# A change to a kernel

A Trainium2 kernel in Tile. Each change is traced through the code before it is run; then its result is given, and at the end why.

## The inputs

From the reference program:

~~~python
D_MODEL = 1024
BATCH = 1
SEQ = 512
DEPTH = 2
POOL_WIDTH = D_MODEL // 4
POOL_WINDOWS = (2, 4, 8, 16)
POOL_GROUPS = len(POOL_WINDOWS)
POOL_GROUP_DIM = POOL_WIDTH // POOL_GROUPS
CONV_WIDTH = D_MODEL // 4
CONV_K = 3
HEAD_DIM = 64
ATTN_HEADS = 8
ATTN_WIDTH = ATTN_HEADS * HEAD_DIM
ROPE_DIM = HEAD_DIM // 4
ROPE_THETA = 500000.0
MOBA_BLOCK = 256
MOBA_TOPK = 3
Q_CHUNK = 32
N_BRANCH = 3
IN_WIDTH = POOL_WIDTH + 3 * CONV_WIDTH + 3 * ATTN_WIDTH + N_BRANCH * D_MODEL
D_FF = -(-8 * D_MODEL // (3 * 256)) * 256
EPS = 1e-6
NEG = -1e30
POS_OFFSET_MAX = 1024
kernel_name = "hybrid_pool_conv_moba_adaln_block"
_drawn_inputs = setup_inputs
def setup_inputs(seed: int = 0) -> dict:
    key = jax.random.key(seed)
    ks = jax.random.split(key, 24)
    L = DEPTH
    def nrm(k, shape, fan_in, gain=1.0):
        return gain * fan_in ** -0.5 * jax.random.normal(k, shape, jnp.float32)
    def gain_init(k, shape):
        return 1.0 + 0.1 * jax.random.normal(k, shape, jnp.float32)
    x = jax.random.normal(ks[0], (BATCH, SEQ, D_MODEL), jnp.float32)
    c = jax.random.normal(ks[1], (BATCH, D_MODEL), jnp.float32)
    positions = (jnp.arange(SEQ, dtype=jnp.int32)[None, :]
                 + jax.random.randint(ks[2], (BATCH, 1), 0, POS_OFFSET_MAX, dtype=jnp.int32))
    return {
        "x": x,
        "c": c,
        "positions": positions,
        "norm1_w": gain_init(ks[3], (L, D_MODEL)),
        "norm2_w": gain_init(ks[4], (L, D_MODEL)),
        "w_ada": nrm(ks[5], (L, D_MODEL, 6 * D_MODEL), D_MODEL, 0.5),
        "b_ada": 0.02 * jax.random.normal(ks[6], (L, 6 * D_MODEL), jnp.float32),
        "w_in": nrm(ks[7], (L, D_MODEL, IN_WIDTH), D_MODEL),
        "pool_w": nrm(ks[8], (L, POOL_GROUPS, POOL_GROUP_DIM, POOL_GROUP_DIM), POOL_GROUP_DIM),
        "pool_scale": gain_init(ks[9], (L, POOL_WIDTH)),
        "conv_w": nrm(ks[10], (L, CONV_K, CONV_WIDTH), CONV_K),
        "q_norm_w": gain_init(ks[11], (L, HEAD_DIM)),
        "k_norm_w": gain_init(ks[12], (L, HEAD_DIM)),
        "p_pool": nrm(ks[13], (L, POOL_WIDTH, D_MODEL), POOL_WIDTH),
        "p_conv": nrm(ks[14], (L, CONV_WIDTH, D_MODEL), CONV_WIDTH),
        "p_attn": nrm(ks[15], (L, ATTN_WIDTH, D_MODEL), ATTN_WIDTH),
        "w_out": nrm(ks[16], (L, D_MODEL, D_MODEL), D_MODEL),
        "w_gate": nrm(ks[17], (L, D_MODEL, D_FF), D_MODEL),
        "w_up": nrm(ks[18], (L, D_MODEL, D_FF), D_MODEL),
        "w_down": nrm(ks[19], (L, D_FF, D_MODEL), D_FF),
    }
def setup_inputs(seed=0):
    import zlib
    import numpy as np
    out = dict(_drawn_inputs(seed))
    spreads = {}
    factors = {'q_norm_w': 8.0, 'k_norm_w': 8.0}
    for name, (base, spread) in spreads.items():
        noise = np.random.default_rng([zlib.crc32(name.encode()), seed]).standard_normal(out[name].shape)
        drawn = base * np.exp(spread * noise) if base else spread * noise
        out[name] = __import__('jax').numpy.asarray(drawn.astype(out[name].dtype))
    for name, factor in factors.items():
        out[name] = (out[name] * factor).astype(out[name].dtype)
    return out
~~~

## The kernel

This version passes the check below. Parts that the changes do not touch are left out, as marked.

~~~python
import math
from collections import deque
from contextlib import ExitStack, nullcontext
import numpy as np
import concourse.bass as bass
import concourse.tile as tile
from concourse import mybir
from concourse._compat import with_exitstack
from concourse.masks import make_identity
F32 = mybir.dt.float32
F32R = mybir.dt.float32r
BF16 = mybir.dt.bfloat16
I32 = mybir.dt.int32
AF = mybir.ActivationFunctionType
ALU = mybir.AluOpType
AX = mybir.AxisListType
PSUM = bass.MemoryType.PSUM
P = 128
D = 1024
S = 512
L = 2
KT = D // P
HEADS = 8
HD = 64
PAIRS = HEADS // 2
TT = S // P
ROPE = HD // 4
HALF = ROPE // 2
THETA = 500000.0
WINDOWS = (2, 4, 8, 16)
NWIN = max(WINDOWS)
BLOCK = 256
DFF = 2816
NF = DFF // P
EPS = 1e-6
NEG = -1e30
SCALE = 1.0 / math.sqrt(HD)
C_BLOCKS = 8
FH = NF // 2
FA = 3
PARTS = ((3, 1, 1), (0, 0, 3), (0, 0, 2), (0, 0, 3))
SUMS_AHEAD = 4
DOTS = (8, 8, 2, 0)
RAW, BIG = 3, 46
C_N1, C_N2, C_ADA, C_PS, C_CW = 0, 8, 16, 64, 66
C_QK = 72
NCOL = 74
SH1, SC1, G1, SH2, SC2, G2 = range(6)
TWO_PI = 2.0 * math.pi
# ... lines 50 to 52 left out
ROUND = 1.5 * 2.0**23
PI_SAFE = 3.1415925
WARM = 9
# ... lines 56 to 59 left out
def hybrid_trunk(ctx, tc, xT, ws, ada, cols, pool_w, qk_w, crow, pos, con, out):
    nc = tc.nc
    V, A, T = nc.vector, nc.scalar, nc.tensor
    const = ctx.enter_context(tc.tile_pool(name="const", bufs=1))
    big = ctx.enter_context(tc.tile_pool(name="big", bufs=BIG))
    wp = ctx.enter_context(tc.tile_pool(name="wp", bufs=4))
    work = ctx.enter_context(tc.tile_pool(name="work", bufs=2))
    small = ctx.enter_context(tc.tile_pool(name="small", bufs=4))
    psum = ctx.enter_context(tc.tile_pool(name="psum", bufs=4, space=PSUM))
    uid = [0]
    def nm(s):
        uid[0] += 1
        return f"{s}{uid[0]}"
    def bigt(dt=F32R):
        return big.tile([P, S], dt, tag="big", name=nm("big"))
    def tmp():
        return work.tile([P, S], F32, tag="tmp", name=nm("tmp"), bufs=5)
    def ps_mm():
        return psum.tile([P, S], F32, tag="mm", name=nm("mm"), bufs=4)
    def ps_pair():
        return psum.tile([P, 2, S], F32, tag="pair", name=nm("pair"), bufs=2)
    def w4(shape, dt=F32):
        return work.tile(shape, dt, tag="w4", name=nm("w4"), bufs=6)
    def sm(shape, dt=F32, tag="sm", bufs=8):
        return small.tile(shape, dt, tag=tag, name=nm(tag), bufs=bufs)
    f32 = lambda ap: ap.bitcast(F32)
    TICK = 4 * S
# ... lines 87 to 90 left out
    def run_bulk(amount):
        credit[0] = min(credit[0] + amount, 4.0)
        while bulk and credit[0] >= 0:
            cost, fn = bulk.popleft()
            credit[0] -= cost
            fn()
    def flush_bulk():
        while bulk:
            bulk.popleft()[1]()
    def tick():
        for f in list(fibers):
            f[0] -= 1
            if f[0] <= 0:
                n = next(f[1], None)
                if n is None:
                    fibers.remove(f)
                else:
                    f[0] = n
        run_bulk(bulk_rate[0])
    def drain():
        while fibers:
            tick()
    def matmul(*a, **k):
        tc.keep_in_program_order(T.matmul(*a, **k))
    def pin(ins):
        return tc.keep_in_program_order(ins)
    def transpose(*a):
        tc.keep_in_program_order(T.transpose(*a))
    def mm3(o, lhs, rhs, start, stop, main=True, **more):
        matmul(o, lhs[0], rhs[0], start=start, stop=False, **more)
        matmul(o, lhs[0], rhs[1], start=False, stop=False, **more)
        matmul(o, lhs[1], rhs[0], start=False, stop=stop, **more)
        if main:
            clock[0] += o.shape[-1]
            if clock[0] >= TICK:
                clock[0] -= TICK
                tick()
    def cut(pair, *ix):
        return pair[0][ix], pair[1][ix]
    def table(func, after):
        A.activation(sm([P, 1], tag="tab", bufs=1), after, func)
    blank = const.tile([P, 1], F32, name="blank")
    V.memset(blank, 0.0)
    table(AF.Silu, blank)
    x = [const.tile([P, S], F32, name=f"x{k}") for k in range(KT)]
    colt = const.tile([P, L, NCOL], F32, name="colt")
    cont = const.tile([P, con.shape[1]], F32, name="cont")
    qkw = const.tile([P, L, 2, ROPE], F32, name="qkw")
    post = const.tile([P, TT], I32, name="post")
    csil = const.tile([P, D], F32, name="csil")
# ... lines 141 to 146 left out
    INVC = [cont[:, 4:4 + NWIN], cont[:, 4 + NWIN:4 + 2 * NWIN]]
    FREQ = cont[:, 4 + 2 * NWIN:4 + 2 * NWIN + HALF]
    ident = const.tile([P, P], F32, name="ident")
    make_identity(nc, ident)
    ones_r = const.tile([P, P], F32R, name="ones")
    ones = f32(ones_r)
    nc.gpsimd.memset(ones, 1.0)
    mask = const.tile([P, P], F32, name="mask")
    nc.gpsimd.memset(mask, 0.0)
    nc.gpsimd.affine_select(out=mask, in_=mask, compare_op=ALU.is_ge, fill=NEG,
                            base=0, pattern=[[-1, P]], channel_multiplier=1)
    epst = const.tile([P, 1], F32, name="epst")
# ... lines 159 to 161 left out
    for blocks in _plan():
        for i, b in enumerate(blocks):
            place[b] = (off, len(blocks), i)
        off += len(blocks) * P * P
    def runs(l, blocks):
        i = 0
        while i < len(blocks):
            off, n, at = place[blocks[i]]
            j = i + 1
            while j < len(blocks) and place[blocks[j]] == (off, n, at + j - i):
                j += 1
            src = ws[l, off:off + n * P * P].rearrange("(p f) -> p f", p=P)
            yield i, j - i, src[:, at * P:(at + j - i) * P]
            i = j
    def fetch(tile, l, blocks):
        for i, n, src in runs(l, blocks):
            nc.sync.dma_start(tile[:, i:i + n].rearrange("p b n -> p (b n)"), src)
    HK = KT // 2
    class Sums:
        def __init__(self, l, m, j):
            self.l, self.m, self.j = l, m, j
        def blocks(self, kk, jj):
            return [(self.m, kk * HK + c, self.j + jj) for c in range(HK)]
        def source(self, kk, jj):
            (_, n, src), = runs(self.l, self.blocks(kk, jj))
            return src
        def begin(self):
            self.s12, self.s43 = w4([P, 2, HK * P]), w4([P, 2, HK * P])
            targets = ((self.s12[:, 0], (1, 1)), (self.s43[:, 1], (0, 0)))
            for dst, _ in targets:
                nc.gpsimd.dma_start(dst, self.source(0, 1))
            for dst, other in targets:
                nc.gpsimd.dma_start(dst, self.source(*other), accum_op=ALU.add)
        def first(self):
            raw = rawt()
            fetch(raw, self.l, self.blocks(0, 0) + self.blocks(1, 0))
            flat = raw.rearrange("p (g b) n -> p g (b n)", g=2)
            pin(V.tensor_add(self.s12[:, 1], self.s12[:, 0], flat[:, 0]))
            pin(V.tensor_add(self.s43[:, 0], self.s12[:, 1], flat[:, 1]))
            return split_w(raw, C_BLOCKS)
        def sums(self, which):
            t = (self.s12, self.s43)[which]
            return split_w(t.rearrange("p g (b n) -> p (g b) n", n=P), C_BLOCKS)
    class GateUp:
        SUBS = 7
        def __init__(self, l, j):
            self.l, self.pair = l, [Sums(l, m, j) for m in ("gate", "up")]
        def begin(self):
            for s in self.pair:
                s.begin()
        def load(self, sub):
            if sub < 2:
                return self.pair[sub].first()
            if sub < 6:
                return self.pair[sub % 2].sums(sub // 2 - 1)
            raw = rawt()
            fetch(raw, self.l, self.pair[0].blocks(1, 1) + self.pair[1].blocks(1, 1))
            return split_w(raw, C_BLOCKS)
    def feed_forward():
        column = lambda m, n: [(m, k, n) for k in range(KT)]
        j0 = 0
        for along, single, pairs in PARTS:
            if along:
                yield from ([(m, k, j0 + j) for m in ("gate", "up") for j in range(along)] for k in range(KT))
            j = j0 + along
            for _ in range(single):
                yield from (column("gate", j), column("up", j))
                j += 1
            for _ in range(pairs):
                yield j
                j += 2
            down = [("down", k, n) for n in range(KT) for k in range(j0, j)]
            yield from (down[i:i + C_BLOCKS] for i in range(0, len(down), C_BLOCKS))
            j0 = j
    items = []
    for l in range(L):
        first_part = [b for b in _plan() if b[0][0] not in ("gate", "up", "down")]
        for blocks in first_part + list(feed_forward()):
            if isinstance(blocks, int):
# ... lines 241 to 244 left out
    at = [0, 0]
    loaded = deque()
    hold, dots_after, last_split, scaled = [None], [None], [None], [None]
    def rawt():
        return wp.tile([P, C_BLOCKS, P], F32, tag="raw", name=nm("raw"), bufs=RAW)
    def split_w(raw, n):
        hi = wp.tile([P, C_BLOCKS, P], F32R, tag="whi", name=nm("whi"), bufs=5)
        A.activation(hi[:, :n], raw[:, :n], AF.Copy)
        lo = wp.tile([P, C_BLOCKS, P], F32R, tag="wlo", name=nm("wlo"), bufs=5)
        with tc.issue_after(hold[0].ins) if hold[0] is not None else nullcontext():
            ins = V.tensor_sub(lo[:, :n], raw[:, :n], f32(hi)[:, :n])
        pin(ins)
        return hi, lo
    split_after, last_hi = [None], [None]
    fetch_after = [None]
    def load_w():
        while at[1] < min(at[0] + 1 + SUMS_AHEAD, len(items)):
            sums, sub = items[at[1]]
            if sums is not None and sub == 0:
                sums.begin()
            at[1] += 1
        sums, what = items[at[0]]
        at[0] += 1
        if sums is not None:
            return sums.load(what)
        l, blocks = what
        raw = rawt()
        with tc.issue_after(fetch_after[0].ins) if fetch_after[0] is not None else nullcontext():
            fetch(raw, l, blocks)
        with tc.issue_after(split_after[0].ins) if split_after[0] is not None else nullcontext():
            return split_w(raw, len(blocks))
    ahead_now = [4]
    def next_w(ahead=None):
        ahead = ahead_now[0] if ahead is None else ahead
        while at[0] < len(items) and len(loaded) <= ahead:
            loaded.append(load_w())
        return loaded.popleft()
    def wblk(w, b):
        return w[0][:, b, :], w[1][:, b, :]
    def wrow(w, b0):
        return (w[0][:, b0:b0 + 4, :].rearrange("p b n -> p (b n)"),
                w[1][:, b0:b0 + 4, :].rearrange("p b n -> p (b n)"))
    mod = [const.tile([P, 6, KT], F32, name=f"mod{l}") for l in range(L)]
    amod = [[const.tile([P, KT], F32, name=f"am{l}{i}") for i in range(2)] for l in range(L)]
    def fold_scale(l, i, j0, j1):
        part = SC1 if i == 0 else SC2
        nw = colt[:, l, (C_N1 if i == 0 else C_N2) + j0:(C_N1 if i == 0 else C_N2) + j1]
        V.scalar_tensor_tensor(amod[l][i][:, j0:j1], mod[l][:, part, j0:j1], 1.0, nw,
                               op0=ALU.add, op1=ALU.mult)
    def ada_dot(aw, l, part, j):
        return V.scalar_tensor_tensor(aw, aw, 1.0, csil, op0=ALU.mult, op1=ALU.mult,
                                      accum_out=mod[l][:, part, j:j + 1])
    def issued_after(ins):
        return tc.issue_after(ins.ins) if ins is not None else nullcontext()
    def ada_first_load(j, after=None, parts=(SC1, SH1)):
        tiles = {}
        for part in parts:
            tiles[part] = w4([P, D])
            with issued_after(after):
                nc.sync.dma_start(tiles[part], ada[0, part, j])
        return tiles
    first_dots = {}
    abias = const.tile([P, KT], F32, name="abias")
    minus = const.tile([P, KT], F32, name="minus")
    def ada_first(j, tiles, part):
        first_dots[j, part] = pin(ada_dot(tiles[part], 0, part, j))
        m = mod[0][:, part, j:j + 1]
        if part == SC1:
            ins = A.activation(amod[0][0][:, j:j + 1], m, AF.Identity, scale=minus[:, j:j + 1],
                               bias=abias[:, j:j + 1])
        else:
            ins = A.activation(m, m, AF.Identity, bias=colt[:, 0, C_ADA + part * KT + j:C_ADA + part * KT + j + 1])
        if j == 0:
            pin(ins)
    def ada_step(l, part, j, early):
        aw = wp.tile([P, D], F32, tag="raw", name=nm("raw"), bufs=RAW) if early else w4([P, D])
        nc.sync.dma_start(aw, ada[l, part, j])
        with tc.issue_after(dots_after[0].ins) if dots_after[0] is not None else nullcontext():
            ins = ada_dot(aw, l, part, j)
        pin(ins)
    def ada_end(l, part):
        m = mod[l][:, part]
        V.tensor_add(m, m, colt[:, l, C_ADA + part * KT:C_ADA + (part + 1) * KT])
        if part in (SC1, SC2):
            fold_scale(l, 0 if part == SC1 else 1, 0, KT)
        if part == G1:
            V.tensor_scalar(m, m, 0.5, None, op0=ALU.mult)
    def ada_tasks(l, parts, early=False):
        out = []
        for part in parts:
            for j in range(KT):
                out.append((1.2, lambda part=part, j=j: ada_step(l, part, j, early)))
            out.append((0.2, lambda part=part: ada_end(l, part)))
        return out
    cosc = const.tile([P, TT, ROPE], F32, name="cosc")
    sins = const.tile([P, TT, ROPE], F32, name="sins")
    def rotary():
        posf = const.tile([P, TT], F32, name="posf")
        pin(V.tensor_copy(posf, post))
        ang = const.tile([P, TT, HALF], F32, name="ang")
        pin(V.tensor_mul(ang, posf.unsqueeze(2).to_broadcast([P, TT, HALF]),
                     FREQ.unsqueeze(1).to_broadcast([P, TT, HALF])))
        for which in range(2):
            y = sm([P, TT, HALF], tag="rope", bufs=4)
            pin(V.tensor_scalar(y, ang, 1.0 / TWO_PI, 0.25 * which, op0=ALU.mult, op1=ALU.add))
            pin(V.tensor_scalar(y, y, ROUND, ROUND, op0=ALU.add, op1=ALU.subtract))
            r = sm([P, TT, HALF], tag="rope", bufs=4)
            pin(V.scalar_tensor_tensor(r, y, -RED1, ang, op0=ALU.mult, op1=ALU.add))
            pin(V.scalar_tensor_tensor(r, y, -RED2, r, op0=ALU.mult, op1=ALU.add))
            pin(V.scalar_tensor_tensor(r, y, -RED3, r, op0=ALU.mult, op1=ALU.add))
            pin(V.tensor_scalar(r, r, 0.5 * math.pi * which, PI_SAFE, op0=ALU.add, op1=ALU.min))
            pin(V.tensor_scalar(r, r, -PI_SAFE, None, op0=ALU.max))
            dst = (sins, cosc)[which]
            pin(A.activation(dst[:, :, :HALF], r, AF.Sin))
            pin(V.tensor_copy(dst[:, :, HALF:], dst[:, :, :HALF]))
    class Norm:
        def __init__(self, one=False):
            self.one = one
            self.low = []
            self.acc = bigt(F32)
            self.last = bigt(F32)
            self.sums = [(bigt(), bigt()) for _ in range(1 if one else 2)]
            self.rstd = bigt(F32)
            self.hi = [bigt() for _ in range(KT)]
            self.lo = [bigt() for _ in range(KT)]
        def add(self, k, lo, hi):
            if k == 0:
                A.activation(self.acc[:, lo:hi], x[k][:, lo:hi], AF.Square)
            elif k < KT - 1:
                sq = tmp()
                A.activation(sq[:, lo:hi], x[k][:, lo:hi], AF.Square)
                V.tensor_add(self.acc[:, lo:hi], self.acc[:, lo:hi], sq[:, lo:hi])
                if k == KT - 2 and not self.one:
                    self.split(0, self.acc[:, lo:hi], lo, hi)
            elif self.one:
                c = slice(lo, hi)
                pin(V.tensor_mul(self.last[:, c], x[k][:, c], x[k][:, c]))
                pin(V.tensor_add(self.acc[:, c], self.acc[:, c], self.last[:, c]))
                self.split(0, self.acc[:, c], lo, hi)
            else:
                c = slice(lo, hi)
                A.activation(self.sums[1][0][:, c], x[k][:, c], AF.Square)
                pin(V.tensor_mul(self.last[:, c], x[k][:, c], x[k][:, c]))
                pin(V.tensor_sub(self.sums[1][1][:, c], self.last[:, c], f32(self.sums[1][0])[:, c]))
        def split(self, i, src, lo, hi):
            c = slice(lo, hi)
            A.activation(self.sums[i][0][:, c], src, AF.Copy)
            V.tensor_sub(self.sums[i][1][:, c], src, f32(self.sums[i][0])[:, c])
        def stat(self, lo, hi, bank):
            parts = [t for s in self.sums for t in s]
            for n, t in enumerate(parts):
                matmul(bank[:, lo:hi], ones_r, t[:, lo:hi], start=(n == 0), stop=(n == len(parts) - 1))
            self.newton(lo, hi, bank)
        def newton(self, lo, hi, bank):
            n = hi - lo
            ss = bank[:, lo:hi]
            y, t = tmp(), tmp()
            A.activation(y[:, :n], ss, AF.Abs_reciprocal_sqrt, bias=epst, scale=1.0 / D)
            V.scalar_tensor_tensor(t[:, :n], ss, D * EPS, y[:, :n], op0=ALU.add, op1=ALU.mult)
            V.scalar_tensor_tensor(t[:, :n], t[:, :n], -0.5 / D, y[:, :n], op0=ALU.mult, op1=ALU.mult)
            V.scalar_tensor_tensor(self.rstd[:, lo:hi], t[:, :n], 1.5, y[:, :n],
                                   op0=ALU.add, op1=ALU.mult)
            self.y = y
        def apply(self, l, i, k, lo, hi):
            a = amod[l][i][:, k:k + 1]
            sh = mod[l][:, SH1 if i == 0 else SH2, k:k + 1]
            t = tmp()
            behind = self.low[-2] if lo > 0 and k == 2 else None
            with tc.issue_after(behind.ins) if behind is not None else nullcontext():
                ins = V.scalar_tensor_tensor(t[:, lo:hi], x[k][:, lo:hi], a, self.rstd[:, lo:hi],
                                             op0=ALU.mult, op1=ALU.mult)
            if k == 0:
                scaled[0] = ins
            A.activation(self.hi[k][:, lo:hi], t[:, lo:hi], AF.Identity, bias=sh)
            ins = V.scalar_tensor_tensor(self.lo[k][:, lo:hi], t[:, lo:hi], sh,
                                         f32(self.hi[k])[:, lo:hi], op0=ALU.add, op1=ALU.subtract)
            self.low.append(ins)
            if i == 1:
                A.activation(self.h[k][:, lo:hi], t[:, lo:hi], AF.Identity, bias=sh)
            return ins
        def first_scaled(self, k):
            self.t = tmp()
            pin(V.scalar_tensor_tensor(self.t, x[k], amod[0][0][:, k:k + 1], self.rstd,
                                       op0=ALU.mult, op1=ALU.mult))
        def first_hi(self, k):
            last_hi[0] = A.activation(self.hi[k], self.t, AF.Identity, bias=mod[0][:, SH1, k:k + 1])
        def first_lo(self, k):
            pin(V.scalar_tensor_tensor(self.lo[k], self.t, mod[0][:, SH1, k:k + 1], f32(self.hi[k]),
                                       op0=ALU.add, op1=ALU.subtract))
        def k(self, k):
            return self.hi[k], self.lo[k]
    def split_from(src, scale=None):
        hi, lo = bigt(), bigt()
        if scale is None:
            A.activation(hi, src, AF.Copy)
            last_split[0] = V.tensor_sub(lo, src, f32(hi))
        else:
            A.activation(hi, src, AF.Copy, scale=scale)
            V.scalar_tensor_tensor(lo, src, scale, f32(hi), op0=ALU.mult, op1=ALU.subtract)
        return hi, lo
    def second(nrm, l, i, bank):
        hold[0] = None
        nrm.stat(BLOCK, S, bank)
        for k, lo, hi in HALVES[3:]:
            nrm.apply(l, i, k, lo, hi)
        loaded.append(load_w())
        for k, lo, hi in REST:
            nrm.apply(l, i, k, lo, hi)
    HALVES = [(k, h * BLOCK, (h + 1) * BLOCK) for h in range(2) for k in range(3)]
    REST = [(k, 0, S) for k in range(3, KT)]
    def rsqrt_small(ss, shape, n):
        v, y, t = sm(shape, tag="rq", bufs=3), sm(shape, tag="rq", bufs=3), sm(shape, tag="rq", bufs=3)
        V.tensor_scalar(v, ss, 1.0 / n, EPS, op0=ALU.mult, op1=ALU.add)
        yi = y.bitcast(I32)
        V.tensor_scalar(yi, v.bitcast(I32), 1, None, op0=ALU.arith_shift_right)
        V.tensor_scalar(yi, yi, -1.0, float(0x5F3759DF), op0=ALU.mult, op1=ALU.add)
        for _ in range(4):
            V.tensor_mul(t, v, y)
            V.scalar_tensor_tensor(t, t, -0.5, y, op0=ALU.mult, op1=ALU.mult)
            V.scalar_tensor_tensor(y, t, 1.5, y, op0=ALU.add, op1=ALU.mult)
        return y
    def qk_evac(which, qk, ss, t, src):
        A.activation(qk[t][:, which], src.rearrange("p (h d) -> p h d", d=HD), AF.Copy)
        sq = tmp()
        A.activation(sq, src, AF.Square)
        V.tensor_reduce(ss[:, t, which, :], sq.rearrange("p (h d) -> p h d", d=HD), axis=AX.X, op=ALU.add)
    def rope_tables(l):
        wc, wsn = sm([P, TT, 2, ROPE], tag="rtab", bufs=2), sm([P, TT, 2, ROPE], tag="rtab", bufs=2)
        for o, src in ((wc, cosc), (wsn, sins)):
            V.tensor_mul(o, src.unsqueeze(2).to_broadcast([P, TT, 2, ROPE]),
                         qkw[:, l].unsqueeze(1).to_broadcast([P, TT, 2, ROPE]))
        return wc, wsn
    def rope(qk, t, wc, wsn):
        shape = [P, 2, HEADS, ROPE]
        r = tmp()
        rot = r[:, :2 * P].rearrange("p (w h d) -> p w h d", h=HEADS, d=ROPE)
        crs = r[:, 2 * P:].rearrange("p (w h d) -> p w h d", h=HEADS, d=ROPE)
        q = qk[t][:, :, :, 0:ROPE]
        V.tensor_mul(rot, q, wc[:, t].unsqueeze(2).to_broadcast(shape))
        V.tensor_mul(crs, q, wsn[:, t].unsqueeze(2).to_broadcast(shape))
        V.tensor_sub(q[:, :, :, 0:HALF], rot[:, :, :, 0:HALF], crs[:, :, :, HALF:ROPE])
        V.tensor_add(q[:, :, :, HALF:ROPE], rot[:, :, :, HALF:ROPE], crs[:, :, :, 0:HALF])
    def to_features(l, qk, which, hp):
        pt = ps_mm()
        for t in range(TT):
            transpose(pt[:, t * P:(t + 1) * P],
                      qk[t][:, which, 2 * hp:2 * hp + 2, :].rearrange("p h d -> p (h d)"), ident)
        return split_from(pt, scale=colt[:, l, C_QK + which:C_QK + which + 1])
    GAP = (2, 3, 3, 3)
    WAIT = (2, 3, 3, 2)
    first_two, last_one = {}, {}
    def unit(hp, i, q, k, v, y, nrq, prq):
        w = P * (i + 1)
        def scores(o, i, n):
            for z, (qa, ka) in enumerate(((0, 0), (0, 1), (1, 0))):
                for a in range(2):
                    r = slice(a * HD, (a + 1) * HD)
                    matmul(o[:, a], q[qa][r, i * P:(i + 1) * P], k[ka][r, :n], start=(z == 0), stop=(z == 2))
        if i == 0:
            s = first_two[hp] = ps_pair()
            for u in range(2):
                scores(s[:, :, u * BLOCK:(u + 1) * BLOCK], u, BLOCK)
            diag = s.rearrange("p a (g c) -> p a g c", c=P)[:, :, 0:TT:TT - 1]
            V.tensor_add(diag, diag, mask.unsqueeze(1).unsqueeze(1).to_broadcast([P, 2, 2, P]))
        elif i == 1:
            s = first_two.pop(hp)[:, :, BLOCK:]
        elif i == 2:
            s, last_one[hp] = ps_pair(), ps_pair()
            for u, o in ((2, s), (3, last_one[hp])):
                scores(o[:, :, :(u + 1) * P], u, (u + 1) * P)
        else:
            s = last_one.pop(hp)
        cell = lambda: sm([P, 2], tag="asm", bufs=16)
        nsc, sc = nrq[:, i, 2 * hp:2 * hp + 2], prq[:, i, 2 * hp:2 * hp + 2]
        m, nb, den = cell(), cell(), cell()
        pr = [tmp() for _ in range(2)]
        if w <= BLOCK:
            V.tensor_reduce(m, s[:, :, :w], axis=AX.X, op=ALU.max)
            V.tensor_mul(nb, m, nsc)
            for a in range(2):
                A.activation(pr[a][:, :w], s[:, a, :w], AF.Exp, bias=nb[:, a:a + 1],
                             scale=sc[:, a:a + 1], accum_out=den[:, a:a + 1])
        else:
            past, own, diag = s[:, :, :BLOCK], s[:, :, BLOCK:w], s[:, :, i * P:w]
            gs, under, mp, nbp, d2 = cell(), cell(), cell(), cell(), cell()
            V.tensor_reduce(gs, past, axis=AX.X, op=ALU.add)
            V.tensor_reduce(mp, past, axis=AX.X, op=ALU.max)
            V.tensor_mul(under, gs, sc)
            V.tensor_scalar(under, under, NEG * BLOCK * SCALE, None, op0=ALU.is_lt)
            V.tensor_add(diag, diag, mask.unsqueeze(1).to_broadcast([P, 2, P]))
            V.scalar_tensor_tensor(mp, under, NEG, mp, op0=ALU.mult, op1=ALU.add)
            V.tensor_reduce(m, own, axis=AX.X, op=ALU.max)
            V.tensor_max(m, m, mp)
            V.tensor_mul(nb, m, nsc)
            V.scalar_tensor_tensor(nbp, under, NEG, nb, op0=ALU.mult, op1=ALU.add)
            if i == TT - 1:
                yield 1
            for a in range(2):
                A.activation(pr[a][:, BLOCK:w], own[:, a], AF.Exp, bias=nb[:, a:a + 1],
                             scale=sc[:, a:a + 1], accum_out=den[:, a:a + 1])
            for a in range(2):
                A.activation(pr[a][:, :BLOCK], past[:, a], AF.Exp, bias=nbp[:, a:a + 1],
                             scale=sc[:, a:a + 1], accum_out=d2[:, a:a + 1])
            V.tensor_add(den, den, d2)
        V.reciprocal(den, den)
        for a in range(2):
            V.tensor_scalar(pr[a][:, :w], pr[a][:, :w], den[:, a:a + 1], None, op0=ALU.mult)
        yield WAIT[i]
        pt = [None] * 2
        for aa in ([0, 1],) if i < 2 else ([0], [1]):
            n = len(aa)
            tp = ps_mm().rearrange("p (j a q) -> p j a q", a=n, q=P)[:, :i + 1]
            for a in aa:
                for j in range(i + 1):
                    transpose(tp[:, j, a - aa[0], :], pr[a][:, j * P:(j + 1) * P], ident)
            both = w4([P, i + 1, n, 2, P], F32R)
            A.activation(both[:, :, :, 0], tp, AF.Copy)
            V.tensor_sub(both[:, :, :, 1], tp, f32(both)[:, :, :, 0])
            for a in aa:
                pt[a] = both[:, :, a - aa[0]]
        yield 2
        po = (s[:, 0] if i >= 2 else ps_mm()).rearrange("p (a h q) -> p a h q", a=2, h=2)
        for a in range(2):
            for j in range(i + 1):
                matmul(po[:, a].rearrange("p h q -> p (h q)"), v[hp // 2][j][:, hp % 2 * 2 + a].rearrange("p h d -> p (h d)"),
                       pt[a][:, j].rearrange("p h q -> p (h q)"), start=(j == 0), stop=(j == i))
        c = slice(i * P, (i + 1) * P)
        t = tmp()
        part, total = t[:HD, :2 * P].rearrange("p (a q) -> p a q", a=2), t[:, 2 * P:3 * P]
        A.activation(part, po[HD:, :, 0], AF.Copy)
        V.tensor_add(part, part, po[:HD, :, 1])
        for a in range(2):
            V.tensor_add(total[a * HD:(a + 1) * HD], part[:, a], po[:HD, a, 0])
        if i == 1:
            yield 1
        A.activation(y[0][:, c], total, AF.Copy)
        V.tensor_sub(y[1][:, c], total, f32(y[0])[:, c])
    def start(gen):
        n = next(gen, None)
        if n is not None:
            fibers.append([n, gen])
    def attention(l, qk, v, nrq, prq, y_attn):
        for hp in range(PAIRS):
            q = to_features(l, qk, 0, hp)
            yield 1
            k = to_features(l, qk, 1, hp)
            y = bigt(), bigt()
            y_attn.append(y)
            yield 2
            for i in range(TT):
                start(unit(hp, i, q, k, v, y, nrq, prq))
                if i < TT - 1:
                    yield GAP[i]
            yield 1
    scratch = ps_pair()
    norm = Norm()
    rows = [ps_mm(), ps_mm()]
    for i in range(WARM):
        if i == 5:
            transpose(scratch[:, 0, :KT], c8, ident[:KT, :KT])
            A.activation(ccol, scratch[:, 0, :KT], AF.Silu)
            table(AF.Abs_reciprocal_sqrt, ccol[:, 0:1])
        if i == 6:
            for j in range(KT):
                transpose(rows[j // 4][:, j % 4 * P:(j % 4 + 1) * P], ccol[:, j:j + 1].to_broadcast([P, P]), ident)
        matmul(scratch[:, 1, :P], ones, ones, start=True, stop=True)
    first = [ada_first_load(0, None, (SC1,))]
    step = []
    pin(V.tensor_scalar(minus, colt[:, 0, C_N1:C_N1 + KT], -1.0, None, op0=ALU.mult))
    pin(V.scalar_tensor_tensor(abias, colt[:, 0, C_ADA + SC1 * KT:C_ADA + (SC1 + 1) * KT], 1.0,
                               minus, op0=ALU.add, op1=ALU.mult))
    sq = [bigt(F32) for _ in range(KT)]
    for k in range(KT):
        if k == 0 or (k % 2 == 1 and k < KT - 1):
            step.append(pin(V.tensor_mul(sq[k], x[k], x[k])))
        else:
            if k in (2, 4):
                h = k // 2 - 1
                pin(A.activation(csil[:, h * S:(h + 1) * S], rows[h], AF.Copy))
            pin(A.activation(sq[k], x[k], AF.Square))
        if k % 2 == 1:
            step.append(pin(V.tensor_add(sq[k], sq[k - 1], sq[k])))
            matmul(scratch[:, 0], ones, sq[k], start=(k == 1), stop=(k == KT - 1))
    first[0].update(ada_first_load(0, step[3], (SH1,)))
    idle = ps_mm()
    for _ in range(WARM2):
        matmul(idle[:, :P], ones, ones, start=True, stop=True)
    y, y2, t = bigt(F32), bigt(F32), bigt(F32)
    A.activation(y, scratch[:, 0], AF.Abs_reciprocal_sqrt, bias=epst, scale=1.0 / D)
    split_after[0] = A.activation(y2, y, AF.Square, scale=(0.5 / D) ** 0.5)
    ada_first(0, first[0], SC1)
    ada_first(0, first[0], SH1)
    pin(V.scalar_tensor_tensor(t, scratch[:, 0], D * EPS, y2, op0=ALU.add, op1=ALU.mult))
    pin(V.scalar_tensor_tensor(norm.rstd, t, 1.5, y, op0=ALU.subtract, op1=ALU.mult))
    norm.first_scaled(0)
    norm.first_hi(0)
    fetch_after[0] = step[4]
    loaded.append(load_w())
    split_after[0] = last_hi[0]
# ... lines 644 to 658 left out
    for l in range(L):
        col = lambda c, n=1: colt[:, l, c:c + n]
        pair_a, pair_b = ps_pair(), scratch
        q_ps = [ps_mm(), pair_a[:, 0], pair_a[:, 1], pair_b[:, 0]]
        f_ps = [ps_mm(), ps_mm(), ps_mm()]
        held = {}
        for n, (k, lo, hi) in enumerate([(k, 0, S) for k in range(KT)] if l == 0 else HALVES + REST):
            if l == 0:
                if k + 3 < KT:
# ... lines 668 to 676 left out
                if k + 2 < KT:
                    norm.first_lo(k + 2)
            if k not in held:
                held[k] = next_w(0 if l == 0 else (2, 1)[n] if n < 2 else None)
            if l > 0 and n == 3:
                bulk.extend(later)
                bulk_rate[0] = 0.75
            w = held[k]
            h = norm.k(k)
            for t in range(lo // P, hi // P):
                if (l > 0, n, t) == (True, 1, 1):
                    second(norm, l, 0, bank)
                mm3(q_ps[t], cut(h, slice(None), slice(t * P, (t + 1) * P)), wrow(w, 0), k == 0, k == KT - 1)
            for z in range(3):
                mm3(f_ps[z][:, lo:hi], wblk(w, 4 + z), cut(h, slice(None), slice(lo, hi)),
                    k == 0 and lo == 0, k == KT - 1)
        del held
        qk = [w4([P, 2, HEADS, HD]) for _ in range(TT)]
        ss = sm([P, TT, 2, HEADS], tag="ssq", bufs=1)
        for t in range(TT):
            qk_evac(0, qk, ss, t, q_ps[t])
        def feature_tile(o, w):
            for k in range(KT):
                mm3(o, wblk(w, k), norm.k(k), k == 0, k == KT - 1)
        def wide():
            pr = ps_pair()
            groups = [ps_mm(), ps_mm(), pr[:, 0], pr[:, 1]]
            for c in range(4):
                w = next_w()
                order = [(kk, t) for kk in range(2) for t in range(TT)]
                for kk, t in sorted(order, key=lambda o: o[1]) if c == 3 else order:
                    k = 2 * c + kk
                    mm3(groups[t], cut(norm.k(k), slice(None), slice(t * P, (t + 1) * P)),
                        wrow(w, 4 * kk), k == 0, k == KT - 1)
            return groups
        pw = {}
        def pool_weights():
            pwr = tmp()[:, :2 * P].rearrange("p (g n) -> p g n", n=P)
            nc.gpsimd.memset(pwr, 0.0)
            for g in range(4):
                r = slice((g % 2) * HD, (g % 2 + 1) * HD)
                nc.sync.dma_start(pwr[r, g // 2, r], pool_w[l, g])
            pw["h"] = work.tile([P, 2, P], F32R, tag="pwh", name=nm("pwh"), bufs=1)
            pw["l"] = work.tile([P, 2, P], F32R, tag="pwl", name=nm("pwl"), bufs=1)
            pin(A.activation(pw["h"], pwr, AF.Copy))
            pin(V.tensor_sub(pw["l"], pwr, f32(pw["h"])))
        pooled = {}
        def pool_chain(j, src):
# ... lines 725 to 727 left out
            def step(shift):
                a_, b_ = cur[0], bigt(F32)
                V.tensor_copy(b_[:, :shift], a_[:, :shift])
                if (j, shift) in ((0, 2), (1, 8)):
                    V.scalar_tensor_tensor(b_[:, shift:], a_[:, :S - shift], M4 if j == 0 else M16,
                                           a_[:, shift:], op0=ALU.mult, op1=ALU.add)
                else:
                    V.tensor_add(b_[:, shift:], a_[:, :S - shift], a_[:, shift:])
                cur[0] = b_
            def finish():
                s_, po = cur[0], tmp()
                V.scalar_tensor_tensor(po[:, NWIN:], s_[:, NWIN:], INV[:, j:j + 1], u[:, NWIN:],
                                       op0=ALU.mult, op1=ALU.subtract)
                V.tensor_mul(po[:, :NWIN], s_[:, :NWIN], INVC[j])
                V.tensor_sub(po[:, :NWIN], po[:, :NWIN], u[:, :NWIN])
                pooled[j] = split_from(po)
            for shift in ((1, 2) if j == 0 else (1, 2, 4, 8)):
                bulk.append((0.6, lambda shift=shift: step(shift)))
            bulk.append((1.5, finish))
        cv = {}
        def conv_chain(j, z):
            def go():
                c = bigt(F32)
                cv[j] = c
                A.activation(c, z, AF.Copy, scale=col(C_CW + 2 * 2 + j))
                for shift, w in ((1, C_CW + 2), (2, C_CW)):
                    V.scalar_tensor_tensor(c[:, shift:], z[:, :S - shift], col(w + j), c[:, shift:],
                                           op0=ALU.mult, op1=ALU.add)
            bulk.append((1.3, go))
# ... lines 757 to 765 left out
        for j in range(2):
            if j == 1:
                pu = ps_mm()
                feature_tile(pu, next_w())
                uc[1] = bigt(F32)
                A.activation(uc[1], pu, AF.Copy)
            pc = ps_mm()
            feature_tile(pc, next_w())
            flush_bulk()
# ... lines 775 to 781 left out
        k_ps = wide()
        for t in range(TT):
            qk_evac(1, qk, ss, t, k_ps[t])
        flush_bulk()
        y_pool, y_conv = [], []
        wc, wsn = rope_tables(l)
        rs = []
        nrq, prq = sm([P, TT, HEADS], tag="nrq", bufs=2), sm([P, TT, HEADS], tag="nrq", bufs=2)
        def rstds():
            y = rsqrt_small(ss, [P, TT, 2, HEADS], HD)
            rs.append(y)
            V.tensor_scalar(nrq, y[:, :, 0], -SCALE, None, op0=ALU.mult)
            V.tensor_scalar(prq, y[:, :, 0], SCALE, None, op0=ALU.mult)
        def scale_k(t):
            V.tensor_mul(qk[t][:, 1], qk[t][:, 1], rs[0][:, t, 1].unsqueeze(2).to_broadcast([P, HEADS, HD]))
        bulk.append((1.6, rstds))
        for t in range(TT):
            bulk.append((1.5, lambda t=t: (scale_k(t), rope(qk, t, wc, wsn))))
        bulk.extend(gains[4:])
        v_ps = wide()
        v = [[bigt().rearrange("p (n h d) -> p n h d", n=4, h=2) for _ in range(TT)] for _ in range(2)]
        for t in range(TT):
            for half in range(2):
                src = v_ps[t][:, half * BLOCK:(half + 1) * BLOCK].rearrange("p (n d) -> p n d", d=HD)
                o = v[half][t]
                A.activation(o[:, :, 0], src, AF.Copy)
                V.tensor_sub(o[:, :, 1], src, f32(o)[:, :, 0])
        flush_bulk()
        m01, y_attn = [], []
        fibers.append([3, attention(l, qk, v, nrq, prq, y_attn)])
        for j in range(2):
            pb = ps_mm()
            feature_tile(pb, next_w())
            V.tensor_mul(cv[j], pb, cv[j])
            y_conv.append(split_from(cv[j]))
            pp = ps_mm()
            mm3(pp, (pw["h"][:, j, :], pw["l"][:, j, :]), pooled[j], True, True)
            y_pool.append(split_from(pp, scale=col(C_PS + j)))
# ... lines 820 to 823 left out
        def gate():
            g = ps_mm()
            feature_tile(g, next_w())
            sg = bigt(F32)
            A.activation(sg, g, AF.Tanh, scale=0.5)
            return sg
        def gated(sg, branch):
            V.scalar_tensor_tensor(sg, sg, 1.0, branch, op0=ALU.add, op1=ALU.mult)
        pcw = None
        for j in range(KT):
# ... lines 834 to 836 left out
            b0 = 4 * (j % 2)
            p1, p2 = ps_mm(), ps_mm()
            for z in range(2):
                mm3(p1, wblk(pcw, b0 + z), y_pool[z], z == 0, z == 1)
# ... lines 841 to 849 left out
        for step, j in GATE2:
# ... lines 851 to 855 left out
            if j % 2 == 0:
                aw_ = next_w()
            p1 = ps_mm()
            for z in range(PAIRS):
                mm3(p1, wblk(aw_, 4 * (j % 2) + z), y_attn[z], z == 0, z == PAIRS - 1)
            t = sg2.pop(j)
            gated(t, p1)
            V.tensor_add(t, t, m01[j])
            merged.append(split_from(t))
        flush_bulk()
        def residual(k, src, lo, hi, part):
            V.scalar_tensor_tensor(x[k][:, lo:hi], src, mod[l][:, part, k:k + 1], x[k][:, lo:hi],
                                   op0=ALU.mult, op1=ALU.add)
        def tail(src_of, wblk_of, part, nk, nrm, last, lead=None, halved=2):
            for n in range(KT - halved):
                if n == KT - halved - 1:
                    flush_bulk()
                o = ps_mm()
                for k in range(nk):
                    mm3(o, wblk_of(n, k), src_of(k), k == 0, k == nk - 1)
                residual(n, o, 0, S, part)
                if nrm is not None:
                    nrm.add(n, 0, S)
                if last:
                    nc.sync.dma_start(out[n * P:(n + 1) * P, :], x[n])
            for h in range(2):
                c = slice(h * BLOCK, (h + 1) * BLOCK)
                for n in range(KT - halved, KT):
                    o = ps_mm()
                    for k in range(nk):
                        if nrm is not None and (h, n, k) == ((1, KT - 2, nk // 2) if halved == 2
                                                             else (1, KT - halved + 1, 2)):
                            lead[0]()
                        mm3(o[:, :BLOCK], wblk_of(n, k), cut(src_of(k), slice(None), c), k == 0, k == nk - 1)
                    wait = hold[0] is not None and halved == 2 and (h, n) == (1, KT - halved)
                    with tc.issue_after(scaled[0].ins) if wait else nullcontext():
                        residual(n, o[:, :BLOCK], h * BLOCK, (h + 1) * BLOCK, part)
                    if nrm is not None:
                        nrm.add(n, h * BLOCK, (h + 1) * BLOCK)
                        if (h, n) == (1, KT - 2 if halved == 2 else KT - halved + 1):
# ... lines 896 to 898 left out
        class Blocks:
            def __init__(self, per, few=2):
                self.per, self.few, self.w = per, few, {}
            def __call__(self, n, k):
                b = n * self.per + k
                c = b // C_BLOCKS
                if c not in self.w:
                    self.w[c] = next_w(2 if n >= KT - self.few else None)
                return wblk(self.w[c], b % C_BLOCKS)
        def lead(nrm, ll, i, bank):
            def go():
                nrm.stat(0, BLOCK, bank)
                rest(slice(0, 1))
            def rest(which=slice(1, 3)):
                for k, lo, hi in HALVES[which]:
                    hold[0] = nrm.apply(ll, i, k, lo, hi)
            return go, rest
# ... lines 916 to 920 left out
        table(AF.Abs_reciprocal_sqrt, t[:, 0:1])
        bank = ps_pair()[:, 0]
        tail(lambda k: merged[k], Blocks(KT), G1, KT, n2, False, lead(n2, l, 1, bank))
        norm = n2
        pair_a = ps_pair()
        f_ps = [ps_mm(), ps_mm(), pair_a[:, 0], pair_a[:, 1], ps_mm(), ps_mm()]
        def glu(g, u):
            t = tmp()
            A.activation(t, g, AF.Silu)
            V.tensor_mul(t, u, t)
            act.append(split_from(t))
        forms = []
        def make_forms(c):
# ... lines 934 to 941 left out
            (a, al), (b, bl) = split_from(one), split_from(two)
            first, later = slice(0, BLOCK), slice(BLOCK, S)
            k1, k2 = norm.k(c), norm.k(HK + c)
            forms.append({"B11": cut(k1, slice(None), first), "B21": cut(k2, slice(None), first),
                          "B22": cut(k2, slice(None), later),
                          "T3": (a[:, first], al[:, first]), "R1": (a[:, later], al[:, later]),
                          "-V": (b[:, first], bl[:, first]), "T4": (b[:, later], bl[:, later])})
        def group(o, w, g, name, start):
            for c in range(HK):
                mm3(o, wblk(w, 4 * g + c), forms[c][name], start and c == 0, c == HK - 1,
                    skip_group_check=not start)
        def glu_pair(last):
            both = range(2)
            e = [ps_pair()[:, 0, :BLOCK] for _ in both]
            a, c = [None] * 2, [None] * 2
            one, two = [None] * 2, [None] * 2
            w = [next_w() for _ in both]
            for z in both:
                group(e[z], w[z], 1, "B21", True)
            for z in both:
                a[z], one[z] = ps_mm()[:, :BLOCK], tmp()
                group(a[z], w[z], 0, "B11", True)
                C11 = one[z][:, :BLOCK]
                A.activation(C11, a[z], AF.Copy)
                V.tensor_add(C11, C11, e[z])
            w = [next_w() for _ in both]
            for z in both:
                c[z], two[z] = ps_mm()[:, :BLOCK], tmp()
                group(c[z], w[z], 0, "R1", True)
                A.activation(two[z][:, BLOCK:], c[z], AF.Copy)
            for z in both:
                group(a[z], w[z], 1, "-V", False)
                A.activation(one[z][:, BLOCK:], a[z], AF.Copy)
            w = [next_w(2 if last else None) for _ in both]
            for z in both:
                group(c[z], w[z], 0, "B22", False)
                C12 = one[z][:, BLOCK:]
                V.tensor_add(C12, C12, c[z])
            for z in both:
                group(a[z], w[z], 1, "T3", False)
                m22 = two[z][:, BLOCK:]
# ... lines 983 to 985 left out
            w = next_w(2 if last else None)
            for z in both:
                group(a[z], w, z, "T4", False)
            (g1, u1), (g2, u2) = one, two
# ... lines 990 to 1057 left out
def _blocks(w):
    k, n = w.shape
    return w.reshape(k // P, P, n // P, P).transpose(0, 2, 1, 3)
# ... lines 1061 to 1086 left out
def _stream(**w):
    w = {m: _blocks(v) for m, v in w.items()}
    return np.concatenate([np.stack([w[m][k, n] for m, k, n in chunk], axis=1).reshape(-1)
                           for chunk in _plan()])
def _columns(v):
    return np.asarray(v).reshape(-1, P).T
def _constants():
    con = np.zeros((P, 4 + 2 * NWIN + HALF), np.float32)
    for j in range(2):
        for p in range(P):
            w = WINDOWS[2 * j + p // HD]
            con[p, j] = 1.0 / w
            con[p, 4 + j * NWIN:4 + (j + 1) * NWIN] = 1.0 / np.minimum(np.arange(NWIN) + 1, w)
    con[:, 2] = np.arange(P) >= HD
    con[:, 3] = np.arange(P) >= HD
    con[:, 4 + 2 * NWIN:] = np.float32(THETA) ** (-np.arange(0, ROPE, 2, dtype=np.float32) / ROPE)
    return con
def _qk_columns(w):
    v = np.concatenate([np.ones(ROPE, np.float32), w[ROPE:]])
    return np.concatenate([v, v])[:, None]
# ... lines 1107 to 1123 left out
def kernel(**inputs):
    import concourse.bacc as bacc
    from concourse.bass_utils import run_bass_kernel_spmd
    arrays = _layout({k: np.asarray(v) for k, v in inputs.items()})
    nc = bacc.Bacc("TRN2", target_bir_lowering=False, num_devices=1)
    args = {k: nc.dram_tensor(f"in_{k}", v.shape, mybir.dt.from_np(v.dtype), kind="ExternalInput").ap()
            for k, v in arrays.items()}
    out = nc.dram_tensor("out_0", (D, S), F32, kind="ExternalOutput").ap()
    with tile.TileContext(nc) as tc:
        hybrid_trunk(tc, out=out, **args)
    r = run_bass_kernel_spmd(nc, [{f"in_{k}": v for k, v in arrays.items()}], core_ids=[0])
    return np.ascontiguousarray(r.results[0]["out_0"].T).reshape(1, S, D)
~~~

## The check

Each version is built for the chip and then run in the instruction-level simulator with its race detector on. The run must end, and the outputs must be finite and agree with the reference within bounds. A version can fail by a data race, a semaphore race, a deadlock, NaN or inf, wrong values, a read of memory that it has not written, or a refusal by the build. The simulator fills memory that was never written with NaN and refuses most reads of bytes that still belong to an earlier tile. Tile gives a tile its slot at its first write; tiles of one tag take their slots in the order in which the code first writes them, while other ready work may be reordered; a deadlock over slots is found when the kernel is built.

## Change 1, to the kernel above

~~~diff
--- before.py
+++ after.py
@@ -490,30 +490,38 @@
             transpose(pt[:, t * P:(t + 1) * P],
                       qk[t][:, which, 2 * hp:2 * hp + 2, :].rearrange("p h d -> p (h d)"), ident)
         return split_from(pt, scale=colt[:, l, C_QK + which:C_QK + which + 1])
-    GAP = (2, 3, 3, 3)
+    ORDER = (1, 0, 2, 3)
+    GAP = (2, 2, 2, 3)
     WAIT = (2, 3, 3, 2)
-    first_two, last_one = {}, {}
+    banks = {}
+    def all_scores(hp, q, k):
+        far, near, short = ps_pair(), ps_pair(), ps_mm().rearrange("p (a n) -> p a n", a=2)
+        place_of = {0: near[:, :, 3 * P:], 1: short, 2: near[:, :, :3 * P], 3: far}
+        streams = []
+        for a, order in enumerate(((1, 0, 2, 3), (2, 1, 0, 3))):
+            r = slice(a * HD, (a + 1) * HD)
+            streams.append(deque((place_of[i][:, a], q[qa][r, i * P:(i + 1) * P], k[ka][r, :(i + 1) * P], z)
+                                 for i in order for z, (qa, ka) in enumerate(((0, 0), (0, 1), (1, 0)))))
+        done = [0, 0]
+        while any(streams):
+            a = 0 if not streams[1] or (streams[0] and done[0] <= done[1]) else 1
+            o, lhs, rhs, z = streams[a].popleft()
+            matmul(o, lhs, rhs, start=(z == 0), stop=(z == 2))
+            done[a] += o.shape[-1]
+        for i in range(TT):
+            banks[hp, i] = near if i == 2 else place_of[i]
+        banks[hp] = near
     def unit(hp, i, q, k, v, y, nrq, prq):
         w = P * (i + 1)
-        def scores(o, i, n):
-            for z, (qa, ka) in enumerate(((0, 0), (0, 1), (1, 0))):
-                for a in range(2):
-                    r = slice(a * HD, (a + 1) * HD)
-                    matmul(o[:, a], q[qa][r, i * P:(i + 1) * P], k[ka][r, :n], start=(z == 0), stop=(z == 2))
+        if i == ORDER[0]:
+            all_scores(hp, q, k)
+        s = banks.pop((hp, i))
         if i == 0:
-            s = first_two[hp] = ps_pair()
-            for u in range(2):
-                scores(s[:, :, u * BLOCK:(u + 1) * BLOCK], u, BLOCK)
-            diag = s.rearrange("p a (g c) -> p a g c", c=P)[:, :, 0:TT:TT - 1]
-            V.tensor_add(diag, diag, mask.unsqueeze(1).unsqueeze(1).to_broadcast([P, 2, 2, P]))
-        elif i == 1:
-            s = first_two.pop(hp)[:, :, BLOCK:]
-        elif i == 2:
-            s, last_one[hp] = ps_pair(), ps_pair()
-            for u, o in ((2, s), (3, last_one[hp])):
-                scores(o[:, :, :(u + 1) * P], u, (u + 1) * P)
-        else:
-            s = last_one.pop(hp)
+            near = banks.pop(hp).rearrange("p a (g c) -> p a g c", c=P)[:, :, 2:]
+            V.tensor_add(near, near, mask.unsqueeze(1).unsqueeze(1).to_broadcast([P, 2, 2, P]))
+        elif i != 2:
+            diag = s[:, :, i * P:]
+            V.tensor_add(diag, diag, mask.unsqueeze(1).to_broadcast([P, 2, P]))
         cell = lambda: sm([P, 2], tag="asm", bufs=16)
         nsc, sc = nrq[:, i, 2 * hp:2 * hp + 2], prq[:, i, 2 * hp:2 * hp + 2]
         m, nb, den = cell(), cell(), cell()
@@ -525,13 +533,12 @@
                 A.activation(pr[a][:, :w], s[:, a, :w], AF.Exp, bias=nb[:, a:a + 1],
                              scale=sc[:, a:a + 1], accum_out=den[:, a:a + 1])
         else:
-            past, own, diag = s[:, :, :BLOCK], s[:, :, BLOCK:w], s[:, :, i * P:w]
+            past, own = s[:, :, :BLOCK], s[:, :, BLOCK:w]
             gs, under, mp, nbp, d2 = cell(), cell(), cell(), cell(), cell()
             V.tensor_reduce(gs, past, axis=AX.X, op=ALU.add)
             V.tensor_reduce(mp, past, axis=AX.X, op=ALU.max)
             V.tensor_mul(under, gs, sc)
             V.tensor_scalar(under, under, NEG * BLOCK * SCALE, None, op0=ALU.is_lt)
-            V.tensor_add(diag, diag, mask.unsqueeze(1).to_broadcast([P, 2, P]))
             V.scalar_tensor_tensor(mp, under, NEG, mp, op0=ALU.mult, op1=ALU.add)
             V.tensor_reduce(m, own, axis=AX.X, op=ALU.max)
             V.tensor_max(m, m, mp)
@@ -563,7 +570,7 @@
             for a in aa:
                 pt[a] = both[:, :, a - aa[0]]
         yield 2
-        po = (s[:, 0] if i >= 2 else ps_mm()).rearrange("p (a h q) -> p a h q", a=2, h=2)
+        po = (s[:, 0] if i == 2 else ps_mm()).rearrange("p (a h q) -> p a h q", a=2, h=2)
         for a in range(2):
             for j in range(i + 1):
                 matmul(po[:, a].rearrange("p h q -> p (h q)"), v[hp // 2][j][:, hp % 2 * 2 + a].rearrange("p h d -> p (h d)"),
@@ -591,11 +598,9 @@
             y = bigt(), bigt()
             y_attn.append(y)
             yield 2
-            for i in range(TT):
+            for n, i in enumerate(ORDER):
                 start(unit(hp, i, q, k, v, y, nrq, prq))
-                if i < TT - 1:
-                    yield GAP[i]
-            yield 1
+                yield GAP[n]
     scratch = ps_pair()
     norm = Norm()
     rows = [ps_mm(), ps_mm()]
~~~

### Trace

1. Hunks in order.
- Constants: adds `ORDER = (1, 0, 2, 3)`, `GAP` becomes (2,2,2,3), `banks` replaces `first_two` and `last_one`.
- `all_scores`: takes two "pair" tiles (`far`, `near`, 2 banks each, bufs=2) and one "mm" tile (`short`, one bank viewed [P,2,256]), then interleaves two streams of score matmuls, one per head `a`.
- Head of `unit`: mask adds move to the front; unit 0 masks its own diagonal and tile 2's.
- Long branch: `diag` and its add removed.
- `po`: reuses `s[:, 0]` only for i == 2; unit 3 now takes an "mm" tile.
- `attention`: units start in `ORDER`, with a `GAP[n]` yield after each, the last included.

2. Shapes. `place_of[0]` = near columns 384:512, rhs `k[r, :128]`. `place_of[1]` = short, 256 columns a head, rhs 256. `place_of[2]` = near 0:384, rhs 384. `place_of[3]` = far, 512 columns, rhs 512. Every output lies in one bank. Operands are F32R slices of 64 partitions starting at 0 (a=0) or 64 (a=1), outputs on 128 PSUM partitions.

3. Banks. Head 0 writes near0, far0 and short[0:256]; head 1 writes near1, far1 and short[256:512]. `r = slice(a * HD, (a + 1) * HD)` makes the two heads different PE row tiles. So `short` is the one bank written by both row tiles. In the old code `o[:, a]` of a pair tile gave each head its own bank.

4. Stream order by hand. S is short, N near, F far; (done0, done1) after each issue.
- a0 S z0 (256,0); a1 N z0 (256,384); a0 S z1 (512,384); a1 N z1 (512,768); a0 S z2 (768,768).
- Tie, `done[0] <= done[1]`: a0 tile 0 N z0 (896,768); a1 N z2 (896,1152); a0 tile 0 z1 (1024), z2 (1152).
- Tie: a0 tile 2 z0 (1536,1152); a1 S z0 (1408); a1 S z1 (1664); a0 tile 2 z1 (1920); a1 S z2 (1920).
- a0 tile 2 z2 (2304); a1 tile 0 z0, z1, z2 (2304); then far groups alternate a0, a1.
Matmul 5 is head 0's last write to `short`; matmul 11 is head 1's first.

5. Accumulation bits. Does one `start=True` fall inside another open group in the same bank? `short`: head 0's group closes at matmul 5 before head 1's start at 11. near0: tile 0 closes at matmul 9, tile 2 starts at 10. near1: tile 2 closes at 7, tile 0 starts at 16. far0 and far1 hold one group each. The Trainium skill, "PSUM — Partial Sum Buffer", states that a first matmul clears the bits and leaves the data, so closed groups keep their sums. No group is interrupted.

6. Row tiles on `short`. The same page states that different row tiles cannot access one PSUM bank at the same time, that software must synchronise them, and that such writes were measured to raise the collision error. What orders matmul 5 (rows 0-63) and matmul 11 (rows 64-127)? The wrapper `tc.keep_in_program_order(T.matmul(...))` fixes issue order only. The two writes touch disjoint columns, so there is no data dependency, and Tile gives two TensorE instructions queue order alone, which does not cover row tiles in one bank; a safe form is one PSUM tile per row tile. Between them stand five matmuls (6 to 10), none behind a semaphore wait on matmul 5: their inputs q and k are already split, and any slot wait concerns earlier readers.

7. Is the gap itself an order? The Trainium skill, "TensorE: Matmul & The Clock Gate", states that matmuls start and end in program order and that row-tiled ones overlap with starts a few ns apart. That gives start(11) after start(5) and end(11) after end(5), not start(11) after end(5). In time, matmuls 6, 8, 9, 10 on row tile 0 follow matmul 5 and likely push matmul 11 past it, but that is timing. No line synchronises the two row tiles. The suspicion stays open: an unordered pair of writes into one bank, on the first call, l=0, hp=0.

8. Masks. Unit 1: `s[:, :, 128:]` of short is columns 128:256, its diagonal. Unit 0: groups `2:` of near are columns 256:384 (tile 2's diagonal, keys 256:384) and 384:512 (tile 0's). Unit 3: far 384:512. Unit 0 is started before unit 2, and its add is traced at once in `start`, so tile 2 is masked before `tensor_reduce(m, own...)`. Each diagonal is masked once; `past` columns 0:256 are unmasked as before.

9. Reads. Unit 0 reads `s[:, :, :128]` of its 128-wide view; unit 1 reads 256 columns a head, all written; unit 2 has `s` = near, `own` = 256:384; unit 3 reads far whole. `po = s[:, 0]` in unit 2 overwrites near0 including tile 0's columns. Unit 0's two Exp are traced before its first yield, unit 2's `po` after two yields, so Tile sees a write after read on the same tile and waits. The P·V matmuls contract over 128 rows; head a's groups run one after the other in that bank.

10. Timing of fibers, with unit 1 started at tick 0: unit 0 at 2, unit 2 at 4, unit 3 at 6, next q at 9, next k at 10, next `all_scores` at 12.
- Unit 1: transposes 3, `po` 5, final split 6.
- Unit 0: transposes 4, `po` 6.
- Unit 2: transposes 7, `po` in near 9.
- Unit 3: Exp 7, transposes 9, `po` 11.
"pair" slots: far is last read at tick 7, near at 9; the next pair tiles are first written at 12. Both are released by instructions traced earlier. The write order is near then far, against allocation order far then near; slots go by first write, so nothing changes. For hp=0 the earlier pair tile of `wide()` was evacuated before `attention`.

11. "mm" slots, bufs=4. `short` is read within tick 0, `tp` and `po` within their own tick. Ticks fire inside main-stream groups; main holds `pb`, `g`, or `p1` and `p2`. With two main tiles open, two slots remain, and each fiber tile's readers are traced before the next allocation without depending on later PE work. Lines 820-823, 834-836, 841-849 and 851-855 are left out, so main's peak holding cannot be fully counted. The old code allocated the same short-lived kind of tile at the same points.

12. SBUF rings. "asm" (16): units 1 and 0 take 3 each, units 2 and 3 take 8 each; unit 3's cells die at tick 7, others in their first tick, so at most 8 persist. "tmp" (5): `pr` of unit 1 lives 0-3, unit 0 2-4, unit 2 4-7, unit 3 6-9, plus unit 1's `t` 5-6. At tick 4 `attention` stands first in `fibers`, so unit 2's `pr` is written before unit 0 resumes: 4 live. At tick 6: unit 2's two, unit 1's `t`, unit 3's two are allocated, but unit 3's are first written at tick 7, so 3 plus unit 0's `t`. At tick 7 four are live. Main's own "tmp" use here is unseen. Unit 3 ends at 11, five ticks after its start, as before; the placement of `drain` is left out.

13. Weighing. Shapes, masks, accumulation groups and visible slot counts close. The remaining fault is step 6: two row tiles write `short` with only queue order and intervening matmuls between them. It is met at the first `all_scores`. The stream orders keep the writes apart in time, so a pass is possible if the detector accepts same-row-tile succession as order; a slot deadlock through unseen lines ranks lower. The forecast is a PSUM bank conflict.

Verdict before the run: it fails with a data race (chance of passing: 42 in 100).

### Result

The version failed with a data race.

~~~text
PsumBankConflict: PSUM bank conflict (core 0): PE WRITE(mm251_1281) and the earlier PE WRITE(mm251_1281) both use PSUM bank 7, partitions 0-31, and nothing orders them: the earlier instruction is PE instruction #558 and engine PE is only synchronized with PE instructions through #529. PSUM collision: two Tensor Engine matmuls from different row tiles (stationary operands at SBUF partitions 0 and 64, tiling mode 64x128) write the same PSUM bank quadrant (partitions 0-127 and 0-127) without ordering. The PE array runs different row tiles of one tiling mode concurrently; on trn2 this is NRT error 1004 (PSUM_COLLISION) at 4 or more fp32 columns per matmul and silently wrong sums at 1-2 columns.
Prior Instruction I-1286 :  PE Matmult out=[dt.float32@mm251_1281_set:[[512, 128], [1, 256]]] in=[dt.float32r@big235_1226_set:[[512, 64], [1, 256]], dt.float32r@big233_1206_set+128:[[512, 64], [1, 128]]] start_tensor_calc=False stop_tensor_calc=True tile_size=(64, 128) tile_position=(0, 0) 
Current Instruction I-1292 :  PE Matmult out=[dt.float32@mm251_1281_set+256:[[512, 128], [1, 256]]] in=[dt.float32r@big235_1226_set+32768:[[512, 64], [1, 256]], dt.float32r@big232_1205_set+32896:[[512, 64], [1, 128]]] start_tensor_calc=True stop_tensor_calc=False tile_size=(64, 128) tile_position=(64, 0) 
~~~

## Trying a fix

Step 6 found it: I-1286 is matmul 5, row tile (0, 0), and I-1292 is matmul 11, row tile (64, 0), both in `short` (mm251_1281, bank 7). A cross-engine wait must separate them; masking each head's diagonal when its group closes supplies one without another bank.

~~~diff
--- before.py
+++ after.py
@@ -509,4 +509,6 @@
             matmul(o, lhs, rhs, start=(z == 0), stop=(z == 2))
             done[a] += o.shape[-1]
+            if z == 2 and o.shape[-1] == BLOCK:
+                V.tensor_add(o[:, P:], o[:, P:], mask)
         for i in range(TT):
             banks[hp, i] = near if i == 2 else place_of[i]
@@ -520,5 +522,5 @@
             near = banks.pop(hp).rearrange("p a (g c) -> p a g c", c=P)[:, :, 2:]
             V.tensor_add(near, near, mask.unsqueeze(1).unsqueeze(1).to_broadcast([P, 2, 2, P]))
-        elif i != 2:
+        elif i == TT - 1:
             diag = s[:, :, i * P:]
             V.tensor_add(diag, diag, mask.unsqueeze(1).to_broadcast([P, 2, P]))
~~~

Head 0's mask add waits for matmul 5, and head 1's first write into that bank must wait for the add, because Tile serializes two engines within a bank. Only 256-column groups take it, so each diagonal is masked once. Bank counts stay unchanged, and near and far keep one head per bank. The main risk is a second fault in slot use around left-out lines; a pass is likelier. Chance of passing: 80 in 100.

The patched version passed the check.

The pass bears out the cause: with the Vector add between the heads' groups in `short`, the conflict is gone; the patched version was not run on a chip. The patch cures the fault and keeps the interleaved streams. It gives up free running: head 1's tile 1 matmuls, and matmuls behind them, wait for head 0's add. "A cross-engine wait must separate them" is too strong: one `ps_mm()` tile per head would also keep the two row tiles out of one bank.

## Why change 1 failed

The rule is in the message and in the Trainium skill, "PSUM — Partial Sum Buffer", which agree: different row tiles may not write one bank and quadrant at once, and software must order them. The original kernel has the same row slices, but `o[:, a]` of a `ps_pair()` tile gave each head its own bank. On a chip an overlap would give error 1004 at 256 columns; whether the five matmuls in between prevent it was not run.

The trace in hindsight. Step 6 decided it, on the pair that step 4 had counted out. The result settles step 7's open doubt: the five matmuls in between do not count as an order. It also removes the slot deadlock that step 13 ranked lower, since the build finished.

Step 12's four live "tmp" tiles at tick 7 are an overcount: unit 2 stands before unit 3 in `fibers`, so unit 2's two `pr` tiles are last read, in its transposes, before unit 3's two are first written. Step 11's last sentence is false: in the old code tile 1's scores lay in a pair tile and unit 3's `po` was `s[:, 0]`, so `short` and unit 3's `po` are "mm" tiles taken at new points. The failure does not turn on it.

Steps 11 and 12 rested partly on left-out lines (main's "mm" and "tmp" use, `drain`).

To carry over. When a change repacks the outputs of matmuls whose operands start at different partitions (here 0 and 64), list for each PSUM bank and quadrant the row tiles that write it. Disjoint columns, program order and matmuls in between do not order two row tiles of one tiling mode in one bank and quadrant; look for a separate tile per row tile, or for a wait or an explicit drain that holds the second write until the first has ended, such as the wait made by another engine's access to that bank between the two.
